# A change to a kernel

A Trainium2 kernel in Tile. Each change is traced through the code before it is run; then its result is given, and at the end why.

## The inputs

From the reference program:

~~~python
D_MODEL = 1024
BATCH = 1
SEQ = 512
DEPTH = 2
CTX_LEN = 256
GRID_W = 64
N_MOD = 6
RMS_EPS = 1e-6
NEG_INF = -1e30
D_POOL = D_MODEL // 2
POOL_WINDOWS = (2, 4, 8, 16)
D_POOL_GROUP = D_POOL // len(POOL_WINDOWS)
NA_HEAD_DIM = 64
D_NA = D_MODEL - D_POOL
NA_HEADS = D_NA // NA_HEAD_DIM
WIN_R = 8
WIN_C = 16
D_IN_EVEN = D_POOL + 3 * D_NA
RW_HEAD = 64
RW_HEADS = D_MODEL // RW_HEAD
DECAY_LORA = 64
AAA_LORA = 64
GATE_LORA = 128
GN_EPS = 64e-5
D_FF = 4 * D_MODEL
DEPTH_2 = 1
MLA_HEADS = 8
MLA_NOPE = 64
MLA_ROPE = 32
MLA_V = 64
MLA_Q_LORA = 512
MLA_KV_LORA = 256
DIL_HEADS = 8
DIL_HEAD_DIM = 64
DIL_PATTERNS = ((128, 1), (512, 4), (2048, 16))
DIL_WIDTH = DIL_HEADS * DIL_HEAD_DIM
MIX_WIDTH = MLA_HEADS * MLA_V + DIL_WIDTH
IN_COLS = MLA_Q_LORA + MLA_KV_LORA + MLA_ROPE + 3 * DIL_WIDTH
D_FF_2 = 2816
CONV_WIDTH = 3
ROPE_THETA = 10000.0
EPS = 1e-6
Q_BLOCK = 128
NEG_INF_2 = -1e30
_drawn_inputs = setup_inputs
def setup_inputs(seed=0):
    out = dict(first_inputs(seed))
    for name, value in second_inputs(seed + 1).items():
        if name != "x":
            out[name + "_2"] = value
    return out
def setup_inputs(seed=0):
    import zlib
    import numpy as np
    out = dict(_drawn_inputs(seed))
    spreads = {}
    factors = {'ev_rpb': 8.0,
     'rw_w1': 8.0,
     'rw_w2': 8.0,
     'rw_a0': 4.463,
     'rw_a1': 5.624,
     'rw_a2': 5.61,
     'rw_kk': 3.672,
     'rw_lnb': 8.0,
     'b_ada_2': 3.474,
     'g_mix_norm_2': 8.0,
     'g_q_lat_2': 8.0,
     'g_kv_lat_2': 8.0,
     'g_mla_q_nope_2': 8.0,
     'g_mla_q_pe_2': 8.0,
     'g_mla_k_nope_2': 8.0,
     'g_mla_k_pe_2': 8.0,
     'g_dil_q_2': 8.0,
     'g_dil_k_2': 8.0,
     'g_ffn_norm_2': 4.488,
     'b_conv_2': 8.0}
    for name, (base, spread) in spreads.items():
        noise = np.random.default_rng([zlib.crc32(name.encode()), seed]).standard_normal(out[name].shape)
        drawn = base * np.exp(spread * noise) if base else spread * noise
        out[name] = jnp.asarray(drawn.astype(out[name].dtype))
    for name, factor in factors.items():
        out[name] = (out[name] * factor).astype(out[name].dtype)
    return out
~~~

## The kernel

This version passes the check below. Parts that the changes do not touch are left out, as marked.

~~~python
import itertools
import math
from contextlib import ExitStack
import numpy as np
import concourse.bass as bass
import concourse.tile as tile
from concourse import mybir
F32 = mybir.dt.float32
F32R = mybir.dt.float32r
BF16 = mybir.dt.bfloat16
I32 = mybir.dt.int32
AF = mybir.ActivationFunctionType
ALU = mybir.AluOpType
AX = mybir.AxisListType
PSUM = bass.MemoryType.PSUM
DRAM = bass.MemoryType.DRAM
NX, NC_, D = 512, 256, 1024
NT = NX + NC_
NEG = -1e30
WSTART = (0, 8, 24, 32)
CH = 64
def _units(w, kb, cw):
    k, m = w.shape
    assert k == kb * 128 and m % cw == 0
    a = w.reshape(kb, 128, m // cw, cw).transpose(2, 1, 0, 3)
    return np.ascontiguousarray(a).reshape(m // cw, 128, kb * cw)
def _ada_units(w):
    a = w.reshape(2, 4, 128, 24, 256).transpose(3, 0, 2, 1, 4)
    return np.ascontiguousarray(a).reshape(24, 2, 128, 1024)
def _colv(v):
    return np.ascontiguousarray(np.asarray(v, np.float32).reshape(-1, 128).T)
COLS = {}
# ... lines 33 to 46 left out
NCOLS = _cols_layout()
CST = {}
def _consts():
# ... lines 50 to 67 left out
        tt = np.arange(64)
# ... lines 69 to 80 left out
    blk = np.concatenate([strict, incl], 1)
    parts["mscan"] = np.concatenate([blk, blk], 0)
    parts["mdiag"] = np.tile(strict[:32, :32], (4, 1))
# ... lines 84 to 110 left out
CST_ARR = _consts()
# ... lines 112 to 130 left out
    def put(name, arr):
        o, n = COLS[name]
        assert arr.shape == (128, n), (name, arr.shape)
        cols[:, o:o + n] = arr
# ... lines 135 to 209 left out
class Split:
    def __init__(self, pool, groups, tag="h", kb=8):
        self.t = {}
        for g, v, n, o in groups:
            self.t[g] = [pool.tile([128, kb, n], F32R, name=f"{tag}_{g}{p}", tag=f"{tag}_{g}{p}") for p in ("hi", "lo")]
    def tok(self, part, g):
        return self.t[g[0]][part][:, :, g[3] % NX:g[3] % NX + g[2]]
    def __call__(self, k, g):
        return [self.t[g[0]][p][:, k, g[3] % NX:g[3] % NX + g[2]] for p in (0, 1)]
class Prog:
    def __init__(self, tc, ins, out, dbg=None, stages=(0, 1, 2)):
        self.tc, self.nc, self.i, self.out, self.dbg = tc, tc.nc, ins, out, dbg
        self.stages = stages
        self.side = None
    def tap(self, name, ap):
        if self.dbg is not None and name in self.dbg:
            self.nc.sync.dma_start(self.dbg[name], ap)
    def col(self, name, j=0, n=1):
        o, k = COLS[name]
        return self.cols[:, o + j:o + j + n]
    def cst(self, name):
        o, n = CST[name]
        return self.cstt[:, o:o + n]
    def pt(self, tag, shape=(128, 512)):
        return self.psp[tag].tile(list(shape), F32, name=tag, tag=tag)
    def wload(self, src, n, queue=None):
        raw = self.wrp.tile([128, 2048], F32, name="wr", tag="wr")
        (queue or self.nc.sync).dma_start(raw[:, :n], src)
        return raw
    def wsplit(self, src, n=2048, eng=None):
        nc = self.nc
        raw = self.wload(src, n)
        hi = self.wsp.tile([128, 2048], F32R, name="wh", tag="wh")
        lo = self.wsp.tile([128, 2048], F32R, name="wl", tag="wl")
        nc.scalar.copy(hi[:, :n], raw[:, :n])
        (eng or nc.vector).tensor_tensor(lo[:, :n], raw[:, :n], hi[:, :n], ALU.subtract)
        return hi, lo
    def mm3(self, out, lhs, rhs, first=True, last=True):
        mm = self.nc.tensor.matmul
        mm(out, lhs[0], rhs[0], start=first, stop=False)
        mm(out, lhs[0], rhs[1], start=False, stop=False)
        return mm(out, lhs[1], rhs[0], start=False, stop=last)
    def split_sb(self, hi, lo, src):
        self.nc.scalar.copy(hi, src)
        self.nc.vector.tensor_tensor(lo, src, hi, ALU.subtract)
    def rsqrt_small(self, v, n, g=""):
        nc = self.nc
        r = self.small.tile([128, n], F32, name="rs_r", tag=f"rs_r{g}")
        t = self.small.tile([128, n], F32, name="rs_t", tag=f"rs_t{g}")
        nc.scalar.activation(t, v, AF.Sqrt)
        nc.vector.reciprocal(r, t)
        nc.vector.tensor_tensor(t, r, r, ALU.mult)
        nc.vector.tensor_tensor(t, t, v, ALU.mult)
        nc.vector.tensor_scalar(t, t, -0.5, 1.5, ALU.mult, ALU.add)
        nc.vector.tensor_tensor(r, r, t, ALU.mult)
        return r
    def bcast(self, r, n, bc=None, ng=1, rb=None):
        nc = self.nc
        nt = n // 128
        rb = rb or self.tmp.tile([128, 4, 128], F32, name="rb", tag="t")
        nc.vector.tensor_copy(rb[:, :nt, :].rearrange("p t (g k) -> p t g k", g=ng),
                              r.rearrange("p (t g) -> p t g", g=ng).unsqueeze(3).to_broadcast([128, nt, ng, 128 // ng]))
        bc = self.pt("st") if bc is None else bc
        for tt in range(nt):
            nc.tensor.matmul(bc[:, tt * 128:(tt + 1) * 128], rb[:, tt, :], self.cst("ident"), start=True, stop=True)
        return bc
    def norms(self):
        self.bp = self.tc.alloc_tile_pool(name=self.uniq("bp"), bufs=3, side="right")
    def uniq(self, name):
        self.nuniq = getattr(self, "nuniq", 0) + 1
        return f"{name}{self.nuniq}"
    def gt(self, g, tag="t", bufs=None):
        return self.bp.tile([128, 256], F32, name=tag, tag=f"{tag}{g}", bufs=bufs)
    def rms_bc(self, blocks, g, eps=1e-6):
        nc = self.nc
        ps = self.pt(f"s{g}")
# ... lines 286 to 291 left out
        for tt in range(2):
            nc.tensor.transpose(ps[:, 256 + tt * 128:384 + tt * 128], acc[:, tt * 128:(tt + 1) * 128], self.cst("ident"))
        v = self.small.tile([128, 2], F32, name="rms_v", tag=f"rms_v{g}")
# ... lines 295 to 297 left out
        return self.bcast(r, 256, ps, rb=self.gt(g).rearrange("p (t k) -> p t k", t=2))
    def modulate(self, blocks, g, bc, acol, scol, hi, lo, f32=None):
        nc = self.nc
        for i, b in enumerate(blocks):
# ... lines 302 to 310 left out
            nc.vector.scalar_tensor_tensor(lo[:, i, :], t, scol(i), hi[:, i, :], ALU.add, ALU.subtract)
    def residual(self, xs, ys, g, bc, gcol):
        nc = self.nc
        for i, (x, y) in enumerate(zip(xs, ys)):
            t = self.gt(g)
            nc.vector.scalar_tensor_tensor(t, y, gcol(i), bc[:, :256], ALU.mult, ALU.mult)
            nc.vector.tensor_tensor(x, x, t, ALU.add)
    def ada_vec(self, wname, bname, vecs, cgs, mod):
# ... lines 319 to 321 left out
        for cg in cgs:
            acc = [self.adap.tile([128, 256], F32, name=f"acc{v}", tag=f"acc{v}", bufs=self.ada_bufs) for v in range(nv)]
            for kq in range(4):
                raw = self.adap.tile([128, 2, 256], F32, name="adaw", tag="adaw", bufs=2)
# ... lines 326 to 338 left out
    def ada_step(self, acc, w, s, first, dve):
# ... lines 340 to 347 left out
        else:
            t = self.adap.tile([128, 256], F32, name="adat", tag="adat", bufs=3)
            nc.scalar.activation(t, w, AF.Copy, scale=s)
            nc.gpsimd.tensor_tensor(acc, acc, t, ALU.add)
    def ada_pool(self, bufs):
        self.ada_bufs = bufs
        self.adap = self.tc.alloc_tile_pool(name=self.uniq("adap"), bufs=2, side="right")
    def ada_sum(self, cg, acc, bname, mod):
        nc = self.nc
        nv = len(acc)
        ps = self.pt(self.adatag)
        for v in range(nv):
            for m in range(2):
                nc.tensor.transpose(ps[:, (m * nv + v) * 128:(m * nv + v + 1) * 128], acc[v][:, m * 128:(m + 1) * 128], self.cst("ident"))
        t = self.small.tile([128, 4], F32, name="ada_t", tag="ada_t")
        nc.vector.tensor_reduce(t[:, :2 * nv], ps[:, :256 * nv].rearrange("p (a b) -> p a b", b=128), AX.X, ALU.add)
        self.ada_bias(t, cg, nv, bname, mod)
    def ada_bias(self, ps, cg, nv, bname, mod):
        self.nc.vector.tensor_tensor(
            mod[:, cg * 2:(cg + 1) * 2, :], ps[:, :2 * nv].rearrange("p (a b) -> p a b", b=nv),
            self.col(bname, cg * 2, 2).unsqueeze(2).to_broadcast([128, 2, nv]), ALU.add)
    def pump(self, bi):
        if self.side is not None:
            with self.tc.issue_after(bi.ins):
                if next(self.side, 0) == 0:
                    self.side = None
    def drain(self):
        if self.side is not None:
            for _ in self.side:
                pass
            self.side = None
    def ada_first(self, act, mod):
# ... lines 380 to 385 left out
        for cg in range(8):
            if cg == 3:
                self.load_x()
            raws.append(room[cg] if cg < 6 else self.wrp.tile([128, 2048], F32, name="wr", tag="wr"))
            nc.sync.dma_start(raws[-1].rearrange("p (h c) -> p h c", h=2), self.i["ada0"][cg].rearrange("h p c -> p h c"))
        nc.sync.dma_start(self.x, self.i["xT"])
        sums = {}
        for cg in range(8):
# ... lines 394 to 404 left out
            acc = [self.adap.tile([128, 256], F32, name="acc", tag=f"acc{cg}{v}", bufs=1) for v in range(2)]
# ... lines 406 to 410 left out
    def run(self):
        tc, nc = self.tc, self.nc
        with ExitStack() as ctx:
            E = ctx.enter_context
            self.const = E(tc.tile_pool(name="const", bufs=1))
            self.small = E(tc.tile_pool(name="small", bufs=3))
# ... lines 417 to 420 left out
            self.dram = E(tc.tile_pool(name="dram", bufs=1, space=DRAM))
            self.cols = c.tile([128, NCOLS], F32, name="cols")
            nc.sync.dma_start(self.cols, self.i["cols"])
            self.cstt = c.tile([128, 128 + 4 + 6 + 64], F32, name="cst")
            nc.gpsimd.dma_start(self.cstt, self.i["cst"][:, :202])
            self.silu = c.tile([128, 3, 8], F32, name="silu")
            nc.scalar.activation(self.silu, self.cols[:, 0:24].rearrange("p (v k) -> p v k", v=3), AF.Silu)
            self.mod = [c.tile([128, 48, 2], F32, name="mod0"), c.tile([128, 48, 2], F32, name="mod1"),
                        c.tile([128, 48, 1], F32, name="mod2")]
# ... lines 430 to 432 left out
    def load_x(self):
        self.xp = self.tc.alloc_tile_pool(name=self.uniq("xp"), bufs=1, side="right")
        self.x = self.xp.tile([128, 8, NX], F32, name="x")
        self.ctx = self.xp.tile([128, 8, NC_], F32, name="ctx")
        self.nc.sync.dma_start(self.ctx, self.i["cT"])
    def psum(self, **bufs):
        for p in reversed(list(self.psp.values())):
            p.release()
        self.psp = {t: self.tc.alloc_tile_pool(name="ps_" + t, bufs=b, space=PSUM) for t, b in bufs.items()}
    def wpools(self, ctx, nr=2, ns=2):
        self.wrp = ctx.enter_context(self.tc.tile_pool(name="wrp", bufs=nr))
        if ns:
            self.wsp = ctx.enter_context(self.tc.tile_pool(name="wsp", bufs=ns))
    def vecs01(self):
        return self.silu[:, 0:2, :].rearrange("p v k -> p k v")
    def groups(self):
        return (("c", 1, NC_, NX), ("x", 0, NX, 0))
    def halves(self, groups):
        return tuple((g, v, 256, o + h) for g, v, n, o in groups for h in range(0, n, 256))
    def stream(self, g):
        _, v, n, o = g
        return [self.ctx[:, i, :] if v else self.x[:, i, o:o + n] for i in range(8)]
    def pair_order(self, a, fine):
        first, rest = fine[0], fine[1:]
        if len(fine) == 2:
            return [(a, fine[0]), (a + 1, fine[0]), (a, fine[1]), (a + 1, fine[1])]
        return [(a, first), (a + 1, first)] + [(u, g) for u in (a, a + 1) for g in rest]
    def ngcol(self, layer, i):
        return lambda j: self.col("ng", (layer * 4 + i) * 8 + j)
    def make_cols(self, layer, gname, part, idx, add1):
        nc = self.nc
        mod = self.mod[layer]
        nv = mod.shape[2]
        t = self.const.tile([128, 8, nv], F32, name=f"mc{layer}_{part}_{idx}")
        g = gname.unsqueeze(2).to_broadcast([128, 8, nv])
        m = mod[:, part * 8:(part + 1) * 8, :]
        if add1:
            nc.vector.scalar_tensor_tensor(t, m, 1.0, g, ALU.add, ALU.mult)
        else:
            nc.vector.tensor_tensor(t, m, g, ALU.mult)
        return t
    def layer0(self):
        tc, nc = self.tc, self.nc
        with ExitStack() as ctx:
            E = ctx.enter_context
            self.wpools(ctx)
            act = E(tc.tile_pool(name="l0act", bufs=1))
            ap = tc.alloc_tile_pool(name="l0att", bufs=1)
            kv = tc.alloc_tile_pool(name="l0kv", bufs=1)
# ... lines 482 to 498 left out
            yp = tc.alloc_tile_pool(name="l0y", bufs=1, side="right")
            y = yp.tile([128, 8, NT], F32, name="y", tag="y")
# ... lines 501 to 521 left out
        def finish(g):
            gi, v = fine.index(g), g[1]
            if g[0] not in h:
                h[g[0]] = Split(act, [q for q in groups if q[0] == g[0]])
            hs = h[g[0]]
            self.modulate(self.stream(g), gi, bcs.pop(g), lambda i: A2[:, i, v:v + 1],
                          lambda i: self.mod[layer][:, 24 + i, v:v + 1], hs.tok(0, g), hs.tok(1, g))
# ... lines 529 to 548 left out
    def mlp(self, layer, h, y, groups):
# ... lines 550 to 555 left out
        with ExitStack() as ctx:
            hp = ctx.enter_context(tc.tile_pool(name="hid", bufs=3))
            tp = ctx.enter_context(tc.tile_pool(name="hidt", bufs=2))
            fine = self.halves(groups)
            for j in range(8):
                fs = [[hp.tile([128, 2, nt], F32R, name=f) for f in ("fh", "fl")] for u in range(2)]
                w = {}
                for u, g in self.pair_order(0, fine) if j == 0 else [(u, g) for u in range(2) for g in groups]:
# ... lines 564 to 566 left out
                    for m in range(2):
# ... lines 568 to 573 left out
                        r = tp.tile([128, 512], F32, name="relu")
# ... lines 575 to 606 left out
    def even_mixer(self, act, ap, kv, h):
        tc, nc = self.tc, self.nc
        vd = self.dram.tile([NX, 512], F32, name="v_rows")
        ahl = [ap.tile([128, 4, NT], F32R, name=n) for n in ("a_hi", "a_lo")]
        qP = kv.tile([128, 4, NT], F32, name="qP")
        kT = kv.tile([128, 4, NT], F32, name="kT")
        vctx = kv.tile([128, 2, 512], F32, name="vctx")
        groups = self.groups()
        def cols(ps, w, m, g):
            _, v, n, o = g
            for k in range(8):
                s = slice(k * 256 + m * 128, k * 256 + (m + 1) * 128)
                bi = self.mm3(ps[:, :n], (w[0][:, s], w[1][:, s]), h(k, g), k == 0, k == 7)
            return bi
# ... lines 621 to 634 left out
        with ExitStack() as ctx:
            E = ctx.enter_context
            p1 = E(tc.tile_pool(name="ev1", bufs=2))
            p2 = E(tc.tile_pool(name="ev2", bufs=2))
            pp = E(tc.tile_pool(name="ev", bufs=1))
            po = pp.tile([128, 4, NT], F32, name="po")
            poolw = pp.tile([128, 512], F32, name="poolw", bufs=1)
            nc.gpsimd.dma_start(poolw, self.i["poolw"])
            for u in (6, 7):
                w = self.wsplit(self.i["evin"][u])
                c0 = (u - 6) * 256
                for tt in range(6):
# ... lines 647 to 653 left out
                    if tt < 4:
                        vs = p1.tile([128, 256], F32, name="vs", tag="psum_w")
# ... lines 656 to 675 left out
            def pooling():
                for u in (0, 1):
                    w = self.wsplit(self.i["evin"][u])
                    for m in range(2):
                        pss = [self.pt("mm") for g in groups]
                        for k in range(8):
                            s = slice(k * 256 + m * 128, k * 256 + (m + 1) * 128)
                            for ps, g in zip(pss, groups):
                                self.mm3(ps[:, :g[2]], (w[0][:, s], w[1][:, s]), h(k, g), k == 0, k == 7)
                            yield
                        for ps, g in zip(pss, groups):
                            self.pool_group(p1, u * 2 + m, ps, g[2], g[3], poolw, po)
# ... lines 688 to 702 left out
    def pool_group(self, p2, gi, ps, n, o, poolw, po):
        nc = self.nc
        W = n + 16
        up = p2.tile([128, NX + 16], F32, name="up", tag="up", bufs=1)
# ... lines 707 to 710 left out
        for i in range(gi + 1):
            nxt = p2.tile([128, NX + 16], F32, name="psum_w", tag="psum_w")
# ... lines 713 to 716 left out
        t = p2.tile([128, NX + 16], F32, name="pool_t", tag="psum_w")
# ... lines 718 to 722 left out
        ps = self.pt("st")
        nc.tensor.matmul(ps[:, :n], poolw[:, gi * 128:(gi + 1) * 128], t[:, :n], start=True, stop=True)
        nc.scalar.activation(po[:, gi, o:o + n], ps[:, :n], AF.Copy, scale=self.col("psc", gi))
    def attend(self, p2, qt, b, qP, kT, vd, vctx, chi, clo):
        nc = self.nc
        O = self.pt("st")
        if b is not None:
            ws = WSTART[b]
            vwin = p2.tile([128, 2, 512], F32, name="vwin", tag="vwin")
            for r in range(8):
                nc.sync.dma_start(vwin[(r % 4) * 32:(r % 4) * 32 + 32, r // 4, :], vd[r * 64 + ws:r * 64 + ws + 32, :])
        for hb in range(4):
            if b is not None:
                nab = p2.tile([128, 2, 256], F32, name="nab", tag="nab")
                nc.sync.dma_start(nab, self.i["nab"][b][:, hb * 512:(hb + 1) * 512].rearrange("p (h k) -> p h k", h=2))
            es = []
            for hh in range(2):
                r = slice(hh * 64, hh * 64 + 64)
                S = self.pt("a")
                e = p2.tile([128, 512], F32, name="e", tag="e", bufs=3)
                m = p2.tile([128, 4], F32, name="m", tag="m", bufs=4)
# ... lines 744 to 776 left out
    def pv(self, pool, out, es, vs):
# ... lines 778 to 780 left out
        for e in es:
# ... lines 782 to 784 left out
            pT = pool.tile([128, 512], F32, name="pT", tag="pT", bufs=3)
# ... lines 786 to 791 left out
    def layer1(self, bcs):
        tc, nc = self.tc, self.nc
        dt = lambda n, shape: self.dram.tile(shape, F32, name=n)
        self.b0, self.b1 = dt("b0", [16, 128, NT]), dt("b1", [16, 128, NT])
# ... lines 796 to 800 left out
        with ExitStack() as ctx:
            E = ctx.enter_context
            with ExitStack() as ctx2:
                self.wpools(ctx2)
                A1 = self.make_cols(1, self.col("ng", 32, 8), 1, 0, True)
                self.features(ctx2, A1, bcs)
                nc.sync.dma_start(xd, self.x)
                self.xp.release()
            self.psum(a=3, f=1, b0=1, b1=1, y=2)
            with ExitStack() as ctx2:
                self.scan(ctx2)
            self.psum(mm=4, s0=1, s1=1, s2=1, b=1)
            self.adatag = "b"
        self.xp = tc.alloc_tile_pool(name="xp", bufs=1)
        self.x = self.xp.tile([128, 8, NX], F32, name="x")
        nc.sync.dma_start(self.x, xd)
        gr = (("x", 0, NX, 0),)
        with ExitStack() as ctx:
            E = ctx.enter_context
            self.wpools(ctx)
            self.norms()
            act = E(tc.tile_pool(name="l1act", bufs=1))
            zp = E(tc.tile_pool(name="l1z", bufs=3))
            cat = Split(act, gr, "cat")
            y = act.tile([128, 8, NX], F32, name="y")
            for i in range(8):
                z = zp.tile([128, NX], F32, name="z")
# ... lines 828 to 836 left out
    def features(self, ctx, A1, bcs):
        tc, nc = self.tc, self.nc
        E = ctx.enter_context
        hp = E(tc.tile_pool(name="l1h", bufs=1))
        hx, hc = hp.tile([128, 8, NX + 2], F32, name="hx"), hp.tile([128, 8, NC_ + 2], F32, name="hc")
        xx, xc = hp.tile([128, 8, NX], F32, name="xx"), hp.tile([128, 8, NC_], F32, name="xc")
# ... lines 843 to 859 left out
        self.psum(mm=4, st=3, a=1)
        self.tmp = E(tc.tile_pool(name="tmp", bufs=3))
        hp = E(tc.tile_pool(name="l1m", bufs=1))
        p2 = E(tc.tile_pool(name="l1f", bufs=2))
        def mix(j, groups):
            hi = hp.tile([128, 8, NT], F32R, name="mixh", tag="mixh")
            lo = hp.tile([128, 8, NT], F32R, name="mixl", tag="mixl")
            for i in range(8):
                for g, v, n, o in groups:
                    h, d = (hc, xc) if g == "c" else (hx, xx)
                    t = self.tmp.tile([128, 512], F32, name="mix_t", tag="t")
                    nc.vector.scalar_tensor_tensor(t[:, :n], d[:, i, :], self.col("mu", j * 8 + i), h[:, i, 1:n + 1], ALU.mult, ALU.add)
                    self.split_sb(hi[:, i, o:o + n], lo[:, i, o:o + n], t[:, :n])
            return hi, lo
        both, xo = self.groups(), (("x", 0, NX, 0),)
        def lora(j, u, groups, evac):
            hi, lo = mix(j, groups)
            w = self.wsplit(self.i["lora1"][u], 1024)
            for g, v, n, o in groups:
                ps = self.pt("mm")
                for k in range(8):
                    s = slice(k * 128, (k + 1) * 128)
                    self.mm3(ps[:, :n], (w[0][:, s], w[1][:, s]), (hi[:, k, o:o + n], lo[:, k, o:o + n]), k == 0, k == 7)
                evac(g, n, ps)
        def evac_dir(dst, func):
            def f(g, n, ps):
                o = 0 if g == "c" else NC_
                nc.scalar.activation(dst[0:64, o:o + n], ps[0:64, :n], func)
                nc.scalar.activation(dst[64:128, o:o + n][:, ::-1], ps[64:128, :n], func)
            return f
        def split(t, n):
            hi, lo = (hp.tile([128, NT], F32R, name=k, tag=k) for k in ("lr_hi", "lr_lo"))
            self.split_sb(hi[:, :n], lo[:, :n], t[:, :n])
            return hi, lo
        def lora2(wname, t, bias, dst, sigmoid):
            hi, lo = split(t, NT)
            w = self.wsplit(self.i[wname])
            for h in range(16):
                s = slice(h * 128, (h + 1) * 128)
                u = p2.tile([128, NT], F32, name="lr_out", tag=("kblk", "kkblk", "rev")[h % 3])
# ... lines 900 to 906 left out
        hw = hp.tile([128, 2, 16], F32, name="hw")
        nc.vector.tensor_scalar(hw[:, 0, :], self.col("w0", 0, 16), 0.5, None, ALU.mult)
        nc.vector.tensor_scalar(hw[:, 1, :], self.col("a0", 0, 16), 0.5, None, ALU.mult)
        cmat = hp.tile([128, 128], F32, name="cmat")
        o, n = CST["cmat"]
        nc.gpsimd.dma_start(cmat, self.i["cst"][:, o:o + n])
        def hidden():
            return p2.tile([128, NT], F32, name="lr", tag="rev")
# ... lines 915 to 921 left out
        def evac_g(g, n, ps):
            nc.scalar.activation(t[:, :NX], ps, AF.Tanh, scale=0.5)
            nc.vector.tensor_scalar(t[:, :NX], t[:, :NX], 0.5, 0.5, ALU.mult, ALU.add)
# ... lines 925 to 927 left out
        for b in range(8):
# ... lines 929 to 931 left out
            u = p2.tile([128, NT], F32, name="g_out", tag=("kblk", "kkblk", "rev")[b % 3])
            nc.scalar.copy(u[:, :NX], ps)
            nc.sync.dma_start(self.gd[s, :], u[:, :NX])
        def rev(src, n, b, fwd, bwd):
            r = p2.tile([128, NT], F32, name="rev", tag="rev")
            if n == NT:
                nc.gpsimd.tensor_copy(r[:, 0:NC_][:, ::-1], src[:, 0:NC_])
                nc.gpsimd.tensor_copy(r[:, NC_:NT][:, ::-1], src[:, NC_:NT])
            else:
                nc.gpsimd.tensor_copy(r[:, 0:n][:, ::-1], src)
            nc.sync.dma_start(fwd[2 * b:2 * b + 2, 0:64, :], src)
            nc.sync.dma_start(bwd[2 * b:2 * b + 2, 64:128, :], r[:, :n])
# ... lines 944 to 956 left out
        def evac_k(b, pss):
            t = p2.tile([128, NT], F32, name="kblk", tag="kblk")
            kk = p2.tile([128, NT], F32, name="kkblk", tag="kkblk")
            kc = self.col("kk", b)
            ss = self.pt("st")
            for i, (ps, o, n) in enumerate(((pss[0], 0, NC_), (pss[1], NC_, NX))):
                nc.scalar.copy(t[:, o:o + n], ps[:, :n])
                sq = self.tmp.tile([128, 512], F32, name="sq", tag="t")
# ... lines 965 to 968 left out
            v = self.small.tile([128, 12], F32, name="kkv", tag="kkv")
# ... lines 970 to 977 left out
        def evac_v(b, pss):
            t = p2.tile([128, NT], F32, name="vblk", tag="kblk")
# ... lines 980 to 982 left out
            r = p2.tile([128, NT], F32, name="rev", tag="rev")
            nc.gpsimd.tensor_copy(r[:, 0:NC_][:, ::-1], t[:, 0:NC_])
            nc.gpsimd.tensor_copy(r[:, NC_:NT][:, ::-1], t[:, NC_:NT])
            for d, src in enumerate((t, r)):
                vt = p2.tile([128, 6, 128], F32, name="vtb", tag="kkblk")
# ... lines 988 to 994 left out
        def evac_r(b, pss):
            t = p2.tile([128, NT], F32, name="rblk", tag="kblk")
            nc.scalar.copy(t[:, :NX], pss[0])
            rev(t[:, :NX], NX, b, self.rd, self.rd)
        proj(0, "wr", xo, evac_r)
    def scan(self, ctx):
        tc, nc = self.tc, self.nc
        E = ctx.enter_context
        self.tmp = E(tc.tile_pool(name="tmp", bufs=3))
        cp = E(tc.tile_pool(name="sc_c", bufs=1))
        fp = E(tc.tile_pool(name="sc_f", bufs=1))
        f2 = E(tc.tile_pool(name="sc_f2", bufs=2))
        hp = E(tc.tile_pool(name="sc_h", bufs=4))
        sp = E(tc.tile_pool(name="sc_s", bufs=1))
        s2 = E(tc.tile_pool(name="sc_s2", bufs=2))
        zp = E(tc.tile_pool(name="sc_z", bufs=2))
        def const(name):
            o, n = CST[name]
            t = cp.tile([128, n], F32, name="c_" + name)
            nc.gpsimd.dma_start(t, self.i["cst"][:, o:o + n])
            return t
        mscan, mdiag = const("mscan"), const("mdiag")
        mreset = cp.tile([128, NT], BF16, name="mreset")
        nc.vector.memset(mreset, 1.0)
        nc.vector.memset(mreset[:, ::CH], 0.0)
        P = cp.tile([128, NT // CH, 1 + CH], F32, name="P")
        nc.vector.memset(P[:, :, 0:1], 1.0)
        T = cp.tile([128, 24, 64], F32, name="T")
        for q in (0, 2):
            nc.gpsimd.memset(T[q * 32:q * 32 + 32, :, 32:64], 0.0)
        al = cp.tile([128, 2, 16], F32, name="al")
        be = cp.tile([128, 2, 16], F32, name="be")
        ka = self.col("ka", 0, 16)
        for slot in range(2):
            rb, rk_ = (slice(0, 64), slice(64, 128)) if slot == 0 else (slice(64, 128), slice(0, 64))
            nc.vector.memset(al[rb, slot, :], -0.5)
            nc.vector.memset(be[rb, slot, :], -0.5)
            nc.vector.tensor_scalar(al[rk_, slot, :], ka[rk_], 0.5, None, ALU.mult)
            nc.vector.tensor_scalar(be[rk_, slot, :], ka[rk_], -0.5, 1.0, ALU.mult, ALU.add)
        for blk in range(8):
            self.scan_block(blk, mscan, mreset, mdiag, P, T, al, be, fp, f2, hp, sp, s2, zp)
    def scan_block(self, blk, mscan, mreset, mdiag, P, T, al, be, fp, f2, hp, sp, s2, zp):
        nc = self.nc
        C0 = math.exp(-0.5)
        NP = NT // CH
        ident = self.cst("ident")
        rows = slice(blk * 128, (blk + 1) * 128)
        cb = f"b{blk % 2}"
        Ld = sp.tile([128, 32, 64], F32, name="Ld", tag="Ld", bufs=2)
        nc.gpsimd.memset(Ld[:, 24:, :], 0.0)
        vb = f2.tile([128, NX], F32, name="vb", tag="vb", bufs=3)
        nc.sync.dma_start(vb, self.vd[rows, :])
        rk = f2.tile([128, 2, 64], F32, name="rk", tag="rk")
        nc.gpsimd.tensor_copy(rk, self.col("rk", blk * 2, 2).unsqueeze(2).to_broadcast([128, 2, 64]))
        dr = (slice(0, 64), slice(64, 128))
        PC = s2.tile([128, 2, NP], F32, name="PC", tag="PC", bufs=3)
        heads = []
        for hd in range(2):
            h = blk * 2 + hd
            def load(name, n, src):
                t = fp.tile([128, n], F32, name=name, tag=name)
                nc.sync.dma_start(t, src[h])
                return t
            base0, base1, rd = load("base0", NT, self.b0), load("base1", NT, self.b1), load("rdup", NX, self.rd)
            s, ta = load("sg", NT, self.sd), load("ta", NT, self.td)
            cs = fp.tile([128, NT], F32, name="cs", tag="cs")
# ... lines 1061 to 1065 left out
            f0 = fp.tile([128, NT], F32, name="f0", tag="sg")
# ... lines 1067 to 1071 left out
            for g in range(3):
                t = fp.tile([128, 4, 2, CH], F32, name="bk", tag="bk", bufs=6)
# ... lines 1074 to 1078 left out
            for g in range(3):
                G = hp.tile([128, 7 if g else 4, 4, CH], F32, name="G", tag=f"G{g > 0}", bufs=12 if g else 5)
                gs = slice(g * 256, (g + 1) * 256)
                for d, kk in enumerate((base0, base1)):
                    nc.vector.tensor_tensor(G[dr[d], d], v3(kk[dr[d], gs]), P[dr[d], g * 4:(g + 1) * 4, :CH], ALU.mult)
                if g:
                    nc.vector.tensor_tensor(G[:, 6], v3(rd[:, (g - 1) * 256:g * 256]), P[:, g * 4:(g + 1) * 4, 1:], ALU.mult)
                Gs.append(G)
            pr = fp.tile([128, NX], F32, name="prod", tag="cs")
            nc.vector.tensor_tensor(pr[0:64, :], rd[0:64, :], ta[0:64, NC_:], ALU.mult)
            nc.vector.tensor_tensor(pr[64:128, :][:, ::-1], rd[64:128, :], f0[64:128, NC_:], ALU.mult)
            bon = self.pt("f")
            vr = slice(hd * 64, hd * 64 + 64)
            nc.tensor.matmul(bon[vr, :], rk[:, hd, :], pr, start=True, stop=True)
            nc.vector.tensor_tensor(vb[vr, :], vb[vr, :], bon[vr, :], ALU.mult)
            heads.append((Gs, bk))
        def products(g, hd):
            Gs, bk = heads[hd]
            p0, na, G = g * 4, 2 if g else 1, Gs[g]
            pss = [self.pt("a").rearrange("p (c a t) -> p c a t", c=4, a=2) for d in range(2)]
# ... lines 1099 to 1112 left out
            nc.gpsimd.tensor_tensor(bg, bg, PC[:, hd, p0:p0 + 4].unsqueeze(2).to_broadcast([128, 4, 128]), ALU.mult)
        def turn(g, hd):
            Gs, bk = heads[hd]
            pt = self.pt("a")
            for c in range(4):
                nc.tensor.transpose(pt[:, c * 128:(c + 1) * 128], bk[g][:, c].rearrange("p a t -> p (a t)"), ident)
            nc.scalar.copy(Gs[g][:, 2:4].rearrange("p d c k -> p c d k"), pt.rearrange("p (c d k) -> p c d k", c=4, d=2))
# ... lines 1120 to 1125 left out
        M = sp.tile([128, 32, 32], F32, name="M")
        tmp = sp.tile([128, 32 * 32], F32, name="Mt", tag="Mt")
# ... lines 1128 to 1136 left out
        Tt = Ld[:, :, :32]
        Dd = sp.tile([128, 32, 32], F32, name="Dd", tag="Mt")
        nc.vector.transpose(Tt.rearrange("p u t -> p t u"), M)
        nc.vector.transpose(Dd.rearrange("p u s -> p s u"), M.rearrange("p t s -> p s t"))
        for q in range(4):
            r = slice(q * 32, q * 32 + 32)
            c0 = (q % 2) * 32
            nc.scalar.copy(T[r, :, c0:c0 + 32], Dd[r, :24, :])
        for hd in range(2):
            fps = self.pt(cb)
            for p in range(NP):
                for d in range(2):
                    a, b = d * 64, d * 64 + 32
                    nc.tensor.matmul(fps[b:b + 32, p * 32:(p + 1) * 32], Ld[a:a + 32, hd * NP + p, 32:64], Dd[a:a + 32, hd * NP + p, :],
                                     start=True, stop=True)
            Fs = M.rearrange("p a b -> p (a b)")[:, hd * NP * 32:(hd + 1) * NP * 32]
            for d in range(2):
                b = d * 64 + 32
                nc.scalar.copy(Fs[b:b + 32, :], fps[b:b + 32, :NP * 32])
            tps = self.pt(cb)
            for p in range(NP):
                for d in range(2):
                    a, b = d * 64, d * 64 + 32
                    nc.tensor.matmul(tps[b:b + 32, p * 32:(p + 1) * 32], Tt[b:b + 32, hd * NP + p, :], Fs[b:b + 32, p * 32:(p + 1) * 32],
                                     start=True, stop=True)
            for d in range(2):
                b = d * 64 + 32
                nc.scalar.copy(T[b:b + 32, hd * NP:(hd + 1) * NP, 0:32], tps[b:b + 32, :NP * 32].rearrange("p (c k) -> p c k", k=32))
        def fold(g):
            n = 2 if g else 1
            for hd in range(2):
                G = heads[hd][0][g]
                pp = self.pt(cb).rearrange("p (c a k) -> p c a k", c=4, a=2)
                for c in range(4):
                    for d in range(2):
                        nc.tensor.matmul(pp[dr[d], c, :n, :], T[dr[d], hd * NP + g * 4 + c, :],
                                         G[dr[d], 2 + d:6 + d:2, c, :] if g else G[dr[d], 2 + d, c, :].unsqueeze(1), start=True, stop=True)
                for d in range(2):
                    o = G[dr[d], 2 + d:6 + d:2] if g else G[dr[d], 2 + d].unsqueeze(1)
                    nc.scalar.copy(o.rearrange("p a c k -> p c a k"), pp[dr[d], :, :n, :])
        Y = (self.pt("y"), self.pt("y"))
        ZU = [None] * (NP + 1)
        def new_zu(p):
            t = zp.tile([128, 2, 2, 2, 64], F32, name="ZU", tag=f"ZU{blk % 2}")
            if p < NP:
                for d in range(2):
                    r = slice(64, 128) if d == 0 else slice(0, 64)
                    src = self.vt[d, p * CH:(p + 1) * CH, rows]
                    nc.sync.dma_start(t[r, d].rearrange("p z h k -> p z (h k)"), src.unsqueeze(1).to_broadcast([64, 2, 128]))
            return t
# ... lines 1187 to 1189 left out
        fold(0)
        for p in range(NP):
            if p + 1 < NP:
                ZU[p + 1] = new_zu(p + 1)
            zu, g, c = ZU[p], p // 4, p % 4
            ps = self.pt(cb)
            h3 = lambda o: ps[:, o:o + 128].rearrange("p (h k) -> p h k", h=2)
            x3, z3 = h3(0), h3(128)
            for hd in range(2):
                for d in range(2):
                    nc.tensor.matmul(x3[dr[d], hd, :], heads[hd][0][g][:, d, c, :], zu[:, d, 0, hd, :], start=True, stop=True)
            nc.scalar.copy(zu[dr[0], 0, 1], x3[dr[0]])
            nc.vector.tensor_copy(zu[dr[1], 1, 1], x3[dr[1]])
            if p + 1 < NP:
                zd = s2.tile([128, 2, 64], F32, name="zdec", tag=f"zdec{blk % 2}", bufs=1)
                for d in range(2):
                    nc.gpsimd.tensor_tensor(zd[dr[d]], zu[dr[d], d, 0], PC[dr[d], :, p].unsqueeze(2).to_broadcast([64, 2, 64]), ALU.mult)
            if p + 1 < NP:
                for hd in range(2):
                    for d in range(2):
                        nc.tensor.matmul(z3[dr[d], hd, :], heads[hd][0][g][:, 2 + d, c, :], zu[:, d, 1, hd, :], start=True, stop=True)
                for d in range(2):
                    nc.vector.tensor_tensor(ZU[p + 1][dr[d], d, 0], zd[dr[d]], z3[dr[d]], ALU.add)
            if p >= 4:
                yc = slice((p - 4) * 64, (p - 3) * 64)
                for hd in range(2):
                    for d in range(2):
                        nc.tensor.matmul(Y[d][dr[hd], yc], zu[dr[d], d, 0, hd, :], heads[hd][0][g][dr[d], 6, c, :], start=True, stop=False)
                for d in range(2):
                    for hd in range(2):
                        nc.tensor.matmul(Y[d][dr[hd], yc], zu[:, d, 1, hd, :], heads[hd][0][g][:, 4 + d, c, :], start=False, stop=True)
            if p in (1, 5):
                fold(g + 1)
        y = self.tmp.tile([128, NX], F32, name="ysb", tag="t")
        nc.scalar.copy(y, Y[0])
        nc.vector.tensor_tensor(y, y, Y[1][:, ::-1], ALU.add)
        if blk == 0:
            self.tap("ysum0", y)
        sq = self.tmp.tile([128, 512], F32, name="sq", tag="t")
        nc.scalar.activation(sq, y, AF.Square)
        ss = self.pt(cb)
        for tt in range(4):
            nc.tensor.matmul(ss[:, tt * 2:tt * 2 + 2], sq[:, tt * 128:(tt + 1) * 128], self.cst("sel64"), start=True, stop=True)
        v = self.small.tile([128, 8], F32, name="gnv", tag="gnv")
        nc.vector.tensor_scalar(v, ss[:, :8], 64e-5, None, ALU.add)
        r = self.rsqrt_small(v, 8)
        bc = self.bcast(r, NX, self.pt(cb), ng=2)
        nc.vector.scalar_tensor_tensor(y, y, self.col("lng", blk), bc, ALU.mult, ALU.mult)
        nc.vector.scalar_tensor_tensor(y, y, self.col("lnb", blk), vb, ALU.add, ALU.add)
        g = f2.tile([128, NX], F32, name="g", tag="g", bufs=1)
        nc.sync.dma_start(g, self.gd[rows, :])
        nc.vector.tensor_tensor(y, y, g, ALU.mult)
        nc.sync.dma_start(self.zd[rows, :], y)
    def dense(self, ps, n, w, stride, off, act, o=0):
        hi, lo = act
        k1 = hi.shape[1]
        for k in range(k1):
            s = slice(k * stride + off, k * stride + off + 128)
            self.mm3(ps[:, :n], (w[0][:, s], w[1][:, s]), (hi[:, k, o:o + n], lo[:, k, o:o + n]), k == 0, k == k1 - 1)
    def rope_tables(self, p, t2, which):
        nc = self.nc
        ang = t2.tile([128, NX], F32, name="ang", tag="ang")
        k = t2.tile([128, NX], F32, name="angk", tag="angk")
# ... lines 1253 to 1264 left out
        sin = p.tile([128, NX], F32, name="sin" + which)
        cos = p.tile([128, NX], F32, name="cos" + which)
# ... lines 1267 to 1273 left out
    def head_norm(self, t2, ps, sel, gcol, dst, rows=slice(0, 128)):
        nc = self.nc
        t = t2.tile([128, NX], F32, name="hn_t", tag="hn_t")
        nc.scalar.copy(t, ps)
        sq = self.tmp.tile([128, 512], F32, name="sq", tag="t")
        nc.scalar.activation(sq, ps, AF.Square)
        ss = self.pt("st")
        for tt in range(4):
            nc.tensor.matmul(ss[:, tt * 2:tt * 2 + 2], sq[:, tt * 128:(tt + 1) * 128], sel, start=True, stop=True)
        v = self.small.tile([128, 8], F32, name="hnv", tag="gnv")
        nc.vector.tensor_scalar(v, ss[:, :8], 1e-6, None, ALU.add)
        bc = self.bcast(self.rsqrt_small(v, 8), NX, ng=2)
        nc.vector.scalar_tensor_tensor(dst[rows], t[rows], gcol[rows], bc[rows], ALU.mult, ALU.mult)
    def rope(self, t2, q, rot, cos, sin, dst, rows=slice(0, 128)):
        nc = self.nc
        ps = self.pt("a")
        nc.tensor.matmul(ps, rot, q, start=True, stop=True)
        t = t2.tile([128, NX], F32, name="rope_t", tag="hn_t")
        nc.vector.tensor_tensor(t[rows], ps[rows], sin[rows], ALU.mult)
        nc.vector.tensor_tensor(q[rows], q[rows], cos[rows], ALU.mult)
        nc.vector.tensor_tensor(dst[rows], q[rows], t[rows], ALU.add)
    def stage2(self, bcs):
# ... lines 1296 to 1298 left out
        with ExitStack() as ctx:
            E = ctx.enter_context
            p = E(tc.tile_pool(name="s2a", bufs=1))
            QD, KD = p.tile([128, 4, NX], F32, name="QD"), p.tile([128, 4, NX], F32, name="KD")
            vdt = p.tile([128, 4, 512], F32, name="vdt")
            ctx1 = ctx.enter_context(ExitStack())
            p1 = ctx1.enter_context(tc.tile_pool(name="s2a1", bufs=1))
            qlh, qll = p1.tile([128, 4, NX], F32R, name="qlh"), p1.tile([128, 4, NX], F32R, name="qll")
            kvh, kvl = p1.tile([128, 2, NX], F32R, name="kvh"), p1.tile([128, 2, NX], F32R, name="kvl")
            kpe = p1.tile([128, NX], F32, name="kpe")
            self.ropec = {}
            for n in ("rotd", "rotm", "invfd", "invfm", "sgnd", "sgnm"):
                o, k = CST[n]
                t = p1.tile([128, k], F32, name="c_" + n)
                nc.gpsimd.dma_start(t, self.i["cst"][:, o:o + k])
                self.ropec[n] = t
            sc = p1.tile([128, 2], F32, name="scg")
            nc.vector.tensor_scalar(sc[:, 0:1], self.col("gq"), 96.0 ** -0.5, None, ALU.mult)
            nc.vector.tensor_scalar(sc[:, 1:2], self.col("gdq"), 0.125, None, ALU.mult)
            with ExitStack() as ctx2:
                E2 = ctx2.enter_context
                self.wpools(ctx2)
                self.tmp = E2(tc.tile_pool(name="tmp", bufs=3))
                t2 = E2(tc.tile_pool(name="s2t", bufs=2))
                h1 = E2(tc.tile_pool(name="s2h", bufs=1))
                A1 = self.make_cols(2, self.col("gmix", 0, 8), 1, 0, True)
                pi = t2.tile([128, NX], I32, name="posi", tag="hn_t")
                nc.gpsimd.dma_start(pi, self.i["pos"].to_broadcast([128, NX]))
                self.posf = h1.tile([128, NX], F32, name="posf")
# ... lines 1328 to 1330 left out
                hi = h1.tile([128, 8, NX], F32R, name="h_hi")
                lo = h1.tile([128, 8, NX], F32R, name="h_lo")
# ... lines 1333 to 1338 left out
                lat = h1.tile([128, 6, NX], F32, name="lat")
# ... lines 1340 to 1344 left out
                for u in range(9):
# ... lines 1346 to 1354 left out
                    for m in range(2):
# ... lines 1356 to 1360 left out
                        else:
                            isq = b < 10
                            qn = t2.tile([128, NX], F32, name="qn", tag="qn")
# ... lines 1364 to 1373 left out
            pb = E(tc.tile_pool(name="s2b", bufs=1, side="right"))
            Q, K = pb.tile([128, 8, NX], F32, name="Q"), pb.tile([128, 8, NX], F32, name="K")
            vm = pb.tile([128, 4, 512], F32, name="vm")
            with ExitStack() as ctx2:
                E2 = ctx2.enter_context
                self.wpools(ctx2)
                self.tmp = E2(tc.tile_pool(name="tmp", bufs=3))
                t2 = E2(tc.tile_pool(name="s2t", bufs=2))
# ... lines 1382 to 1394 left out
                for u in range(2):
                    w = self.wsplit(self.i["wqb"][u])
                    for m in range(4):
                        ps = self.pt("mm")
                        self.dense(ps, NX, w, 512, m * 128, (qlh, qll))
                        qn = t2.tile([128, NX], F32, name="qn", tag="qn")
# ... lines 1401 to 1403 left out
            with ExitStack() as ctx2:
                E2 = ctx2.enter_context
                act = E2(tc.tile_pool(name="s2act", bufs=1))
                chi, clo = act.tile([128, 8, NX], F32R, name="c_hi"), act.tile([128, 8, NX], F32R, name="c_lo")
                with ExitStack() as ctx3:
                    t2 = ctx3.enter_context(tc.tile_pool(name="s2at", bufs=2))
                    t1 = ctx3.enter_context(tc.tile_pool(name="s2am", bufs=1))
                    self.psum(mm=2, st=2, a=2, b=2)
                    masks = []
                    for n in ("mcaus", "mdil"):
                        o, k = CST[n]
                        t = t1.tile([128, k], F32, name="c_" + n)
# ... lines 1416 to 1430 left out
        self.psum(mm=6, s0=1, s1=1)
        with ExitStack() as ctx:
            E = ctx.enter_context
            self.wpools(ctx)
            self.norms()
            p = E(tc.tile_pool(name="s2f", bufs=1))
            A2 = self.make_cols(2, self.col("gffn", 0, 8), 4, 1, True)
            hi, lo = p.tile([128, 8, NX], F32R, name="h_hi"), p.tile([128, 8, NX], F32R, name="h_lo")
            y = p.tile([128, 8, NX], F32, name="y")
# ... lines 1440 to 1444 left out
            hp = E(tc.tile_pool(name="s2hid", bufs=14))
            t2 = E(tc.tile_pool(name="s2ft", bufs=2))
            for half in range(2):
                hid = []
                for m in range(half * 11, half * 11 + 11):
                    w = self.wsplit(self.i["wup"][m])
                    uv = []
                    for gv in range(2):
# ... lines 1453 to 1455 left out
                        t = t2.tile([128, NX], F32, name="conv", tag=f"conv{gv}")
# ... lines 1457 to 1463 left out
                    fh, fl = hp.tile([128, NX], F32R, name="fh"), hp.tile([128, NX], F32R, name="fl")
# ... lines 1465 to 1478 left out
    def cst_selm(self, p):
        o, n = CST["selm"]
        self.selm = p.tile([128, n], F32, name="c_selm")
        self.nc.gpsimd.dma_start(self.selm, self.i["cst"][:, o:o + n])
        return self.selm
    def causal(self, t2, i, kind, mask, Q, K, vm, QD, KD, vdt, chi, clo):
# ... lines 1485 to 1487 left out
        O = self.pt("st")
        v = vm if kind == 0 else vdt
        for hb in range(4):
            es = []
            for h in (hb * 2, hb * 2 + 1):
                S = self.pt("a")
# ... lines 1494 to 1498 left out
                s = t2.tile([128, 512], F32, name="s", tag="s", bufs=3)
                m = t2.tile([128, 4], F32, name="m", tag="m", bufs=4)
# ... lines 1501 to 1509 left out
_OUT = ((8, 128, NX), "float32")
def kernel(**inputs):
    import concourse.bacc as bacc
    from concourse.bass_utils import run_bass_kernel_spmd
    arrays = prep(inputs)
    nc = bacc.Bacc("TRN2", target_bir_lowering=False, num_devices=1)
    ins = {k: nc.dram_tensor(f"in_{k}_dram", v.shape, mybir.dt.from_np(v.dtype), kind="ExternalInput").ap() for k, v in arrays.items()}
    out = nc.dram_tensor("out_0_dram", _OUT[0], F32, kind="ExternalOutput").ap()
    with tile.TileContext(nc, schedule_with_timeline_sim=True) as tc:
        Prog(tc, ins, out).run()
    r = run_bass_kernel_spmd(nc, [{f"in_{k}_dram": v for k, v in arrays.items()}], core_ids=[0])
    y = r.results[0]["out_0_dram"].reshape(D, NX)
    return np.ascontiguousarray(y.T).reshape(1, NX, D)
~~~

## The check

Each version is built for the chip and then run in the instruction-level simulator with its race detector on. The run must end, and the outputs must be finite and agree with the reference within bounds. A version can fail by a data race, a semaphore race, a deadlock, NaN or inf, wrong values, a read of memory that it has not written, or a refusal by the build. The simulator fills memory that was never written with NaN and refuses most reads of bytes that still belong to an earlier tile. Tile gives a tile its slot at its first write; tiles of one tag take their slots in the order in which the code first writes them, while other ready work may be reordered; a deadlock over slots is found when the kernel is built.

## Change 1, to the kernel above

~~~diff
--- before.py
+++ after.py
@@ -806,7 +806,8 @@
                 self.features(ctx2, A1, bcs)
                 nc.sync.dma_start(xd, self.x)
                 self.xp.release()
-            self.psum(a=3, f=1, b0=1, b1=1, y=2)
+            self.psum(b=1, a=2, f=1, y=4)
+            self.chain = self.pt("b")
             with ExitStack() as ctx2:
                 self.scan(ctx2)
             self.psum(mm=4, s0=1, s1=1, s2=1, b=1)
@@ -1039,7 +1040,6 @@
         NP = NT // CH
         ident = self.cst("ident")
         rows = slice(blk * 128, (blk + 1) * 128)
-        cb = f"b{blk % 2}"
         Ld = sp.tile([128, 32, 64], F32, name="Ld", tag="Ld", bufs=2)
         nc.gpsimd.memset(Ld[:, 24:, :], 0.0)
         vb = f2.tile([128, NX], F32, name="vb", tag="vb", bufs=3)
@@ -1087,7 +1087,7 @@
             pr = fp.tile([128, NX], F32, name="prod", tag="cs")
             nc.vector.tensor_tensor(pr[0:64, :], rd[0:64, :], ta[0:64, NC_:], ALU.mult)
             nc.vector.tensor_tensor(pr[64:128, :][:, ::-1], rd[64:128, :], f0[64:128, NC_:], ALU.mult)
-            bon = self.pt("f")
+            bon = self.pt("a")
             vr = slice(hd * 64, hd * 64 + 64)
             nc.tensor.matmul(bon[vr, :], rk[:, hd, :], pr, start=True, stop=True)
             nc.vector.tensor_tensor(vb[vr, :], vb[vr, :], bon[vr, :], ALU.mult)
@@ -1143,21 +1143,21 @@
             c0 = (q % 2) * 32
             nc.scalar.copy(T[r, :, c0:c0 + 32], Dd[r, :24, :])
         for hd in range(2):
-            fps = self.pt(cb)
+            fps = self.pt("f")
             for p in range(NP):
                 for d in range(2):
                     a, b = d * 64, d * 64 + 32
                     nc.tensor.matmul(fps[b:b + 32, p * 32:(p + 1) * 32], Ld[a:a + 32, hd * NP + p, 32:64], Dd[a:a + 32, hd * NP + p, :],
                                      start=True, stop=True)
-            Fs = M.rearrange("p a b -> p (a b)")[:, hd * NP * 32:(hd + 1) * NP * 32]
+            Fs = Ld[:, hd * NP:(hd + 1) * NP, 32:64]
             for d in range(2):
                 b = d * 64 + 32
-                nc.scalar.copy(Fs[b:b + 32, :], fps[b:b + 32, :NP * 32])
-            tps = self.pt(cb)
+                nc.scalar.copy(Fs[b:b + 32], fps[b:b + 32, :NP * 32].rearrange("p (c k) -> p c k", k=32))
+            tps = self.pt("f")
             for p in range(NP):
                 for d in range(2):
                     a, b = d * 64, d * 64 + 32
-                    nc.tensor.matmul(tps[b:b + 32, p * 32:(p + 1) * 32], Tt[b:b + 32, hd * NP + p, :], Fs[b:b + 32, p * 32:(p + 1) * 32],
+                    nc.tensor.matmul(tps[b:b + 32, p * 32:(p + 1) * 32], Tt[b:b + 32, hd * NP + p, :], Fs[b:b + 32, p, :],
                                      start=True, stop=True)
             for d in range(2):
                 b = d * 64 + 32
@@ -1166,7 +1166,7 @@
             n = 2 if g else 1
             for hd in range(2):
                 G = heads[hd][0][g]
-                pp = self.pt(cb).rearrange("p (c a k) -> p c a k", c=4, a=2)
+                pp = self.pt("f").rearrange("p (c a k) -> p c a k", c=4, a=2)
                 for c in range(4):
                     for d in range(2):
                         nc.tensor.matmul(pp[dr[d], c, :n, :], T[dr[d], hd * NP + g * 4 + c, :],
@@ -1174,7 +1174,7 @@
                 for d in range(2):
                     o = G[dr[d], 2 + d:6 + d:2] if g else G[dr[d], 2 + d].unsqueeze(1)
                     nc.scalar.copy(o.rearrange("p a c k -> p c a k"), pp[dr[d], :, :n, :])
-        Y = (self.pt("y"), self.pt("y"))
+        Y = [self.pt("y") for d in range(2)]
         ZU = [None] * (NP + 1)
         def new_zu(p):
             t = zp.tile([128, 2, 2, 2, 64], F32, name="ZU", tag=f"ZU{blk % 2}")
@@ -1187,12 +1187,13 @@
         ZU[0] = new_zu(0)
         for d in range(2):
             nc.gpsimd.memset(ZU[0][d * 64:d * 64 + 64, d, 0], 0.0)
-        fold(0)
+        for g in range(3):
+            fold(g)
         for p in range(NP):
             if p + 1 < NP:
                 ZU[p + 1] = new_zu(p + 1)
             zu, g, c = ZU[p], p // 4, p % 4
-            ps = self.pt(cb)
+            ps = self.chain[:, blk % 2 * 256:]
             h3 = lambda o: ps[:, o:o + 128].rearrange("p (h k) -> p h k", h=2)
             x3, z3 = h3(0), h3(128)
             for hd in range(2):
@@ -1218,8 +1219,6 @@
                 for d in range(2):
                     for hd in range(2):
                         nc.tensor.matmul(Y[d][dr[hd], yc], zu[:, d, 1, hd, :], heads[hd][0][g][:, 4 + d, c, :], start=False, stop=True)
-            if p in (1, 5):
-                fold(g + 1)
         y = self.tmp.tile([128, NX], F32, name="ysb", tag="t")
         nc.scalar.copy(y, Y[0])
         nc.vector.tensor_tensor(y, y, Y[1][:, ::-1], ALU.add)
@@ -1227,13 +1226,12 @@
             self.tap("ysum0", y)
         sq = self.tmp.tile([128, 512], F32, name="sq", tag="t")
         nc.scalar.activation(sq, y, AF.Square)
-        ss = self.pt(cb)
         for tt in range(4):
-            nc.tensor.matmul(ss[:, tt * 2:tt * 2 + 2], sq[:, tt * 128:(tt + 1) * 128], self.cst("sel64"), start=True, stop=True)
+            nc.tensor.matmul(Y[0][:, tt * 2:tt * 2 + 2], sq[:, tt * 128:(tt + 1) * 128], self.cst("sel64"), start=True, stop=True)
         v = self.small.tile([128, 8], F32, name="gnv", tag="gnv")
-        nc.vector.tensor_scalar(v, ss[:, :8], 64e-5, None, ALU.add)
+        nc.vector.tensor_scalar(v, Y[0][:, :8], 64e-5, None, ALU.add)
         r = self.rsqrt_small(v, 8)
-        bc = self.bcast(r, NX, self.pt(cb), ng=2)
+        bc = self.bcast(r, NX, Y[1], ng=2)
         nc.vector.scalar_tensor_tensor(y, y, self.col("lng", blk), bc, ALU.mult, ALU.mult)
         nc.vector.scalar_tensor_tensor(y, y, self.col("lnb", blk), vb, ALU.add, ALU.add)
         g = f2.tile([128, NX], F32, name="g", tag="g", bufs=1)
~~~

### Trace

1. The hunks, in order.
- PSUM pools become `b=1, a=2, f=1, y=4`; `self.chain` is one `[128, 512]` tile of tag `b`, taken once before `scan`.
- `cb` is removed.
- `bon` moves from tag `f` to tag `a`.
- `fps`, `tps` move to tag `f`; `Fs` moves from `M` to `Ld[:, hd*12:(hd+1)*12, 32:64]`.
- `pp` moves to tag `f`.
- `Y` becomes a list of two `y` tiles.
- `fold(0..2)` all run before the `p` loop; `ps` becomes a view of `self.chain`.
- The in-loop `fold(g + 1)` is removed.
- `ss` becomes `Y[0]`; the `bc` target becomes `Y[1]`.

2. Banks. Each tile is 512 fp32, one 2 KiB bank. 1 + 2 + 1 + 4 = 8, the same as the old 3 + 1 + 1 + 1 + 2. `self.psum(mm=4, ...)` releases pool `b` after the scan, and no printed line uses `self.chain` later. Is `cb` still named? Its six printed uses (`fps`, `tps`, `pp`, `ps`, `ss`, `bc`) are all replaced. Lines 1061 to 1078, 1099 to 1112, 1120 to 1125 and 1128 to 1136 are left out.

3. Tag `a` with two slots. Can a third tile wait on a tile that is freed only after it? `bon` is written by one matmul and read by `tensor_tensor(vb[vr, :], vb[vr, :], bon[vr, :], ...)`. Heads 0 and 1 take one slot each and free it on that read. `products` holds two `pss` tiles together, exactly the pool size. `turn` takes one `pt` and frees it at its `nc.scalar.copy`, which reads only `pt`. Block `blk+1`'s `bon` waits for block `blk`'s last `a` tile, which is evacuated before block `blk`'s chain. The printed lines give no cycle. The readers of `pss` and the call order of `products` and `turn` are left out.

4. Tag `f` with one slot. The order per block is `fps`, `tps` (head 0), `fps`, `tps` (head 1), then six `pp`. `fps` is freed by the two copies into `Fs`, `tps` by the copies into `T`, `pp` by the copies into `G`. None of these readers needs the next `f` tile. The old code ran the same sequence through a one-slot tag per parity; now the next block's `fps` waits only for the last `pp` copy, which precedes the chain.

5. `Fs` inside `Ld`. With `NP = 12`, `b` is 32 or 96 and `a` is 0 or 64. The copy writes partitions 32:64 and 96:128, units `hd*12` to `hd*12+11`, columns 32:64. The source is `fps[b:b+32, :384]` as `[32, 12, 32]`, which matches. Does the write destroy something read later? The `fps` matmuls read `Ld[a:a+32, ., 32:64]`, partitions 0:32 and 64:96, which are disjoint from it. `Tt = Ld[:, :, :32]` uses columns 0:32, also disjoint. The `tps` matmul reads `Fs[b:b+32, p, :]`, shape `[32, 32]`, an SBUF operand starting on the same partition as `Tt[b:b+32, ...]`; the copy wrote it under the tile `Ld`. Any earlier reader of those columns, while `M` is built, precedes the copy in the trace and is ordered by Tile.

6. Early folds. `fold(g)` reads `T[dr[d], hd*12 + g*4 + c]`, units 0 to 23, all complete after step 5's loop. It rewrites `G[dr[d], 2+d]` and, for `g > 0`, `G[dr[d], 4+d]`. The chain reads rows `2+d`, `4+d` of group `g` only from `p = 4g`. The old folds ran at `p = 1` and `p = 5`, before 4 and 8, so those trips see folded data in both versions. No chain instruction writes `T` or `G`. All six `G` tiles are written in the head loop, so no slot count changes. The removed block takes with it only waits on the `cb` slot.

7. The chain view. Even blocks: `ps = chain[:, 0:]`, `x3` at columns 0:128, `z3` at 128:256. Odd blocks: `chain[:, 256:]`, `x3` at 256:384, `z3` at 384:512, in bounds. Every matmul there has `start=True, stop=True`. The Trainium skill, PSUM — Partial Sum Buffer, states that a first matmul clears written-bits over the bank and quadrants but leaves data. No group stays open, so a neighbouring block's start harms nothing.

8. Bank conflicts on the chain. The same page states that two engines on one bank and quadrant collide even at disjoint columns. Trip `p = 0`, block 0: PE writes `x3`; ScalarE reads partitions 0:64, VectorE 64:128; PE then writes `z3`, after both copies because it reads `zu[:, d, 1]`. At `p = 1` the `x3` matmuls read `ZU[1][dr[d], d, 0]`, written by the VectorE adds that read `z3`. Matmul `d = 0` writes partitions 0:64 and follows add `d = 0`. At `p = 11` only `x3` is used. Across blocks, block 1's matmul into 256:384 shares the bank with block 0's reads. Both lie in one tile, and Tile serialises same-bank pairs of different engines within a tensor. The `x3` and `z3` matmuls contract over all 128 rows of `zu[:, ...]`, so no two row tiles write this bank.

9. `Y[0]` as `ss`. The matmuls into `Y[0][:, 0:8]` read `sq`, which comes from `y`, which comes from `nc.scalar.copy(y, Y[0])`; the old contents are consumed first. Each has `start=True` and covers 128 partitions, so it overwrites. The last `Y` groups closed at `p = 11` with `stop=True`. `tensor_scalar(v, Y[0][:, :8], ...)` reads only fresh columns.

10. `Y[1]` as `bc`. `bcast` writes four 128-column pieces, 0:512, each `start=True`. They depend on `r`, hence on `sq`, hence on the add that read `Y[1][:, ::-1]`. The final `scalar_tensor_tensor` has one PSUM input, `bc`. With `y=4`, blocks 0 and 1 hold two slots each; block 2's first write at `p = 4` waits for block 0's tail, which needs nothing from block 2.

11. Weighing. No printed line yields a wrong value, a stale read or a slot cycle. The possible faults, in order: a slot deadlock on tag `a` at two slots if the omitted call order needs a third live tile, then a bank conflict on `self.chain`. The riskiest new access is the odd block's matmul into `chain[:, 256:384]` beside the even block's reads; `self.chain = self.pt("b")` makes both one tensor, which Tile serialises. The forecast is a pass.

Verdict before the run: it passes the check (chance of passing: 70 in 100).

### Result

The version passed the check.

## Why change 1 passed

A near version failed with a data race:

~~~text
PsumBankConflict: PSUM bank conflict (core 0): PE WRITE(y_14069) and the earlier PE WRITE(y_14069) both use PSUM bank 6, partitions 0-31, and nothing orders them: the earlier instruction is PE instruction #7161 and engine PE is only synchronized with PE instructions through #7160. PSUM collision: two Tensor Engine matmuls from different row tiles (stationary operands at SBUF partitions 0 and 64, tiling mode 64x64) write the same PSUM bank quadrant (partitions 0-63 and 0-63) without ordering. The PE array runs different row tiles of one tiling mode concurrently; on trn2 this is NRT error 1004 (PSUM_COLLISION) at 4 or more fp32 columns per matmul and silently wrong sums at 1-2 columns.
[cut]
~~~

From that version to this one (the hunks that bear on the fault; 5 others are left out):

~~~diff
--- before.py
+++ after.py
@@ -1175,5 +1175,5 @@
                     o = G[dr[d], 2 + d:6 + d:2] if g else G[dr[d], 2 + d].unsqueeze(1)
                     nc.scalar.copy(o.rearrange("p a c k -> p c a k"), pp[dr[d], :, :n, :])
-        Y = self.pt("y")
+        Y = [self.pt("y") for d in range(2)]
         ZU = [None] * (NP + 1)
         def new_zu(p):
@@ -1213,14 +1213,14 @@
                     nc.vector.tensor_tensor(ZU[p + 1][dr[d], d, 0], zd[dr[d]], z3[dr[d]], ALU.add)
             if p >= 4:
-                yc = slice((p - 4) * 64, (p - 3) * 64), slice((11 - p) * 64, (12 - p) * 64)
-                tk = slice(None), slice(None, None, -1)
+                yc = slice((p - 4) * 64, (p - 3) * 64)
                 for hd in range(2):
                     for d in range(2):
-                        nc.tensor.matmul(Y[dr[hd], yc[d]], zu[dr[d], d, 0, hd, :], heads[hd][0][g][dr[d], 6, c, tk[d]], start=p < 8, stop=False)
+                        nc.tensor.matmul(Y[d][dr[hd], yc], zu[dr[d], d, 0, hd, :], heads[hd][0][g][dr[d], 6, c, :], start=True, stop=False)
                 for d in range(2):
                     for hd in range(2):
-                        nc.tensor.matmul(Y[dr[hd], yc[d]], zu[:, d, 1, hd, :], heads[hd][0][g][:, 4 + d, c, tk[d]], start=False, stop=p >= 8)
+                        nc.tensor.matmul(Y[d][dr[hd], yc], zu[:, d, 1, hd, :], heads[hd][0][g][:, 4 + d, c, :], start=False, stop=True)
         y = self.tmp.tile([128, NX], F32, name="ysb", tag="t")
-        nc.scalar.copy(y, Y)
+        nc.scalar.copy(y, Y[0])
+        nc.vector.tensor_tensor(y, y, Y[1][:, ::-1], ALU.add)
         if blk == 0:
             self.tap("ysum0", y)
~~~

The rule is that two matmuls from different row tiles of one tiling mode must not write the same PSUM bank and quadrant unordered. The message states it, and the Trainium skill, PSUM — Partial Sum Buffer, gives the same measurement.

The exposed place is `matmul(Y[d][dr[hd], yc], zu[dr[d], d, 0, hd, :], ...)`. Its stationary operand is 64×64 and starts at partition 0 for `d = 0` and 64 for `d = 1`, while both outputs sit on `dr[hd]`. `Y = [self.pt("y") for d in range(2)]` gives each `d` its own bank, so each bank sees one 64-row tile. The earlier passing kernel had the same protection as a tuple.

The near version had `Y = self.pt("y")` and wrote `Y[dr[hd], yc[d]]`. For `hd = 0` both directions hit partitions 0-63 of one bank, matching "partitions 0 and 64, tiling mode 64x64". The message names no trip; likely `p = 4`, columns 0:64 and 448:512. Disjoint columns do not help.

The new shared tile `self.chain` is free of this fault because the `x3` and `z3` matmuls use all 128 rows.

The skill page also quotes the vendor as barring different row tiles from a whole bank, which is stricter than the message's quadrant rule. `fps`, `tps` and `pp` rely on separate quadrants; their behaviour on a chip was not run.

The trace in hindsight. Steps 7 to 10 decided it, but none tested the `Y` matmuls for row tiles; step 8 applied that test to `self.chain` alone.

Step 8 is false at "after both copies because it reads `zu[:, d, 1]`": the `d = 0` matmul reads only ScalarE's copy, and `d = 1` only VectorE's.

Step 10 is false at "The final `scalar_tensor_tensor` has one PSUM input, `bc`": the first of the two reads `bc`; the last reads `vb` and no PSUM.

Step 4 is false at "The old code ran the same sequence": the old tag also held `ps`, `ss` and `bc`, and its last four `pp` tiles came inside the `p` loop. Step 2 lists lines 1061 to 1078 as left out, but lines 1066, 1072 and 1073 are printed.

Steps 2, 3 and 5 rested on left-out lines. The result settles both faults the trace named: tag `a` builds at two slots, and the simulator found no conflict on `self.chain`. The chip was not run.

To carry over. When a change merges, shares or reallocates PSUM tiles, list for each bank the start partition and row count of every matmul's stationary operand. Matmuls from different row tiles of one tiling mode that write the same quadrant need separate tiles or an order between them, even at disjoint columns.
